# A change to a kernel

A Trainium2 kernel in raw Bass. Each change is traced through the code before it is run; then its result is given, and at the end why.

## The inputs

From the reference program:

~~~python
D_MODEL = 2048
BATCH = 1
SEQ = 256
DEPTH = 2
MIX_WIDTH = D_MODEL
A_HEAD_DIM = 64
A_WIDTH = 3 * D_MODEL // 8
A_Q_HEADS = A_WIDTH // A_HEAD_DIM
A_KV_HEADS = A_Q_HEADS // 3
A_GROUP = A_Q_HEADS // A_KV_HEADS
A_KV_WIDTH = A_KV_HEADS * A_HEAD_DIM
WINDOW = 128
ATTN_BLOCK = 128
ROPE_THETA = 500000.0
ROT_DIM = A_HEAD_DIM // 4
B_WIDTH = D_MODEL // 4
B_CONV_WIDTH = 31
C_HEAD_DIM = 128
C_HEADS = (MIX_WIDTH - A_WIDTH - B_WIDTH) // C_HEAD_DIM
C_WIDTH = C_HEADS * C_HEAD_DIM
C_CONV_WIDTH = 4
CHUNK = 64
EPS = 1e-6
MAX_POS_OFFSET = 4096
COL_SPLITS = (A_WIDTH, A_KV_WIDTH, A_KV_WIDTH, A_WIDTH,
              2 * B_WIDTH, B_WIDTH,
              3 * C_WIDTH, C_HEADS, C_HEADS, C_WIDTH)
IN_COLS = sum(COL_SPLITS)
HEAD_V = 128
N_HEADS_TOTAL = D_MODEL // HEAD_V
DIFF_HEADS = N_HEADS_TOTAL // 2
GLA_HEADS = N_HEADS_TOTAL // 4
RET_HEADS = N_HEADS_TOTAL - DIFF_HEADS - GLA_HEADS
DIFF_QK = HEAD_V // 2
GLA_DK = HEAD_V // 2
GLA_DV = HEAD_V
GLA_TAU = 16.0
def setup_inputs(seed=0):
    out = dict(first_inputs(seed))
    for name, value in second_inputs(seed + 1).items():
        if name != "x":
            out[name + "_2"] = value
    return out
def setup_inputs(seed=0):
    import zlib
    import numpy as np
    out = dict(_drawn_inputs(seed))
    spreads = {}
    factors = {'q_norm_w': 8.0,
     'k_norm_w': 8.0,
     'sinks': 18.779,
     'b_conv_b': 3.23,
     'b_ln_w': 6.011,
     'b_ln_b': 6.714,
     'b_pw_b': 3.665,
     'c_onorm_w': 3.172,
     'gla_gate_b_2': 4.125,
     'head_gain_2': 3.266,
     'ln2_g_2': 3.252,
     'conv_b_2': 3.287,
     'final_g_2': 8.457}
    for name, (base, spread) in spreads.items():
        noise = np.random.default_rng([zlib.crc32(name.encode()), seed]).standard_normal(out[name].shape)
        drawn = base * np.exp(spread * noise) if base else spread * noise
        out[name] = __import__('jax').numpy.asarray(drawn.astype(out[name].dtype))
    for name, factor in factors.items():
        out[name] = (out[name] * factor).astype(out[name].dtype)
    return out
~~~

## The kernel

This version passes the check below. Parts that the changes do not touch are left out, as marked.

~~~python
from contextlib import ExitStack
import math
import numpy as np
import concourse.bass as bass
from concourse import mybir
F32 = mybir.dt.float32
F32R = mybir.dt.float32r
I32 = mybir.dt.int32
ACT = mybir.ActivationFunctionType
ALU = mybir.AluOpType
AX = mybir.AxisListType
MUL, ADD, SUB, MAX, MIN, GE = ALU.mult, ALU.add, ALU.subtract, ALU.max, ALU.min, ALU.is_ge
D, T, IN1, IN2, DFF = 2048, 256, 6668, 6176, 5632
# ... lines 14 to 54 left out
class Steps:
    def __init__(self, sem, names):
        self.sem, self.names = sem, names
# ... lines 58 to 60 left out
    def __call__(self, name):
        assert self.names[self.count] == name, (name, self.names[self.count])
        self.count += 1
        return self.sem, 1
    def at(self, name):
        return self.sem, self.place[name]
class Count:
    def __init__(self, sem):
        self.sem = sem
    def __call__(self):
        return self.sem, 1
    def at(self, n):
        return self.sem, n + 1
# ... lines 74 to 89 left out
def walk(e, chunks):
# ... lines 91 to 127 left out
    for l in range(2):
# ... lines 129 to 131 left out
        for name, _ in C1CH:
# ... lines 133 to 139 left out
    for l in range(2):
# ... lines 141 to 143 left out
        for name, _ in C2CH:
# ... lines 145 to 173 left out
C1CH = [("uba", [(2048, 512)]), ("ubg", [(2560, 512)]), ("ba", [(5888, 12)]), ("qkv0", [(3584, 512)]), ("qkv1", [(4096, 512)]),
        ("qkv2", [(4608, 512)]), ("qa0", [(0, 512)]), ("qa1", [(512, 512)]), ("qkv3", [(5120, 512)]),
        ("qkv4", [(5632, 256), (5900, 256)]), ("zc", [(6156, 512)]), ("va", [(1024, 256), (1792, 256)]),
# ... lines 177 to 183 left out
MERGED = {"1o": [k for _, t in MERGE1 for k in t], "2o": [k for _, t in MERGE2 for k in t]}
# ... lines 185 to 226 left out
def program(nc, a, out):
    with ExitStack() as ctx:
        def sb(name, shape, dt=F32):
            return ctx.enter_context(nc.sbuf_tensor(name, shape, dt))
        def sem(name):
            return ctx.enter_context(nc.semaphore(name))
        def steps(name, names):
            return Steps(sem(name), names)
        def count(name):
            return Count(sem(name))
        T, A, V, G, Y = nc.tensor, nc.scalar, nc.vector, nc.gpsimd, nc.sync
# ... lines 238 to 244 left out
        AR = sb("AR", [128, 16896])
        SM = sb("SM", [128, 768])
        with nc.sbuf_tensor("Zh", [128, 8, 256], F32R) as Zh, nc.sbuf_tensor("Zl", [128, 8, 256], F32R) as Zl:
            pass
        ZA = sb("ZA", [128, 4096])
        ONES = sb("ONES", [128, 128])
        C1 = sb("C1", [128, 1544])
# ... lines 252 to 257 stand in the diff
        ident = C1[:, 0:128]
        UINC = C1[:, 128:256]
        MINC = C1[:, 256:384]
        MS = [C1[:, 384 + 128 * n:512 + 128 * n] for n in range(7)]
        MATT = C1[:, 1280:1536]
        MCAU = C1[:, 1408:1536]
        INVF = C1[:, 1536:1544]
        EPS = SM[:, 766:767]
        def ar(o, *shape, of=AR):
# ... lines 267 to 281 left out
        def bank(b, n=512):
            return PS[:, b, 0:n]
# ... lines 284 to 292 left out
        raw_in = [sem(f"raw_in{i}") for i in range(NRAW)]
        narrow_in = sem("narrow_in")
        raw_at, landed = {}, [0] * NRAW
        for j, (mat, segs, width, row, kp) in enumerate(plan):
# ... lines 297 to 300 left out
                raw_at[j] = narrow_in, 16 * (1 + sum(1 for i in range(j) if plan[i][4] != KP))
        w_hi, w_lo, w_used = count("w_hi"), count("w_lo"), count("w_used")
        x_added = count("x_added")
        p_sq, p_sum, p_rs = count("p_squares"), count("p_sum"), count("p_rstd")
        p_tr, p_gt, p_hi, p_lo = count("p_turned"), count("p_gained"), count("p_hi"), count("p_lo")
# ... lines 306 to 322 stand in the diff
        ea, ep, ed = [], [], []
        for name, _ in C1CH:
            if name in ("qa0", "qa1"):
                ea += [name + ".0", name + ".1"]
            elif name != "ba":
# ... lines 328 to 336 left out
                else:
                    ea += [name + (".cp" if name == "uba" else ".th")]
                    ed += [] if name == "uba" else [name + ".g"]
        e_act, e_pe, e_dve = steps("leave1_act", per_layer(ea)), steps("leave1_pe", per_layer(ep)), steps("leave1_dve", per_layer(ed))
        narrow_names = ["1.0", "1.1", "2.0", "2.1"]
        n_act = steps("narrow_act", [f"{p}.{n}" for p in narrow_names for n in ("copy", "out0", "out1")])
        n_pe = steps("narrow_pe", narrow_names)
# ... lines 344 to 366 left out
        c_act, c_pe, c_dve = steps("c_act", per_layer(ca)), steps("c_pe", per_layer(cp_)), steps("c_dve", per_layer(cd))
        i_lt, i_in, i_out, i_ttm = sem("lt_stored"), sem("base_in"), sem("base_stored"), sem("ttm_in")
        i_pool = steps("base_pool", per_layer(["zero"] + [f"{n}{j}" for j in range(1, 31) for n in ("mul", "add")] + ["one"]))
        b_act = steps("b_act", per_layer(["id0", "id1", "id2", "id3", "sq", "vln", "vrs", "af0", "af1", "af2", "af3", "th",
                                          "pb0", "pb1", "pb2", "pb3"]))
        b_pe = steps("b_pe", per_layer(["mean", "var", "pw0", "pw1"]))
        b_dve = steps("b_dve", per_layer([f"t{j}_{c}" for j in range(30) for c in R4] + ["mu", "cen", "nrm", "si", "out"]))
# ... lines 374 to 393 left out
        a_act, a_pe, a_dve = steps("a_act", per_layer(aa_)), steps("a_pe", per_layer(ap)), steps("a_dve", per_layer(ad))
        fa, fp, fd = [], [], []
        for name, _ in C2CH:
            if name in ("gv", "rv", "dv0", "dv1"):
                fa += [name + ".0", name + ".1"]
            elif name != "ga":
                fa += [name + ".sc0", name + ".sc1"]
                fp += [name + ".tr"]
                fa += [name + ".q", name + ".k0", name + ".k1"] if name == "gqk" else [name + (".th" if name in ("gr", "rg") else ".cp")]
                fd += [name + ".g"] if name in ("gr", "rg") else []
        s_act, s_pe, s_dve = steps("leave2_act", per_layer(fa)), steps("leave2_pe", per_layer(fp)), steps("leave2_dve", per_layer(fd))
# ... lines 405 to 414 left out
        g_act, g_pe, g_dve = steps("gla_act", per_layer(ga_)), steps("gla_pe", per_layer(gp)), steps("gla_dve", per_layer(gd))
# ... lines 416 to 431 left out
        d_act, d_pe, d_dve = steps("diff_act", per_layer(da)), steps("diff_pe", per_layer(dp)), steps("diff_dve", per_layer(dd))
        ra = ["zab", "zexp", "ul"] + [f"e{k}{h}" for h in R4 for k in (1, 2)]
        rp = ["rot0", "rot1"]
        rd = ["z", "u", "c0", "c1", "ur", "cm", "cp", "sp", "lg"] + [f"{n}{h}" for h in R4 for n in ("ge", "le", "ad")]
# ... lines 436 to 440 left out
        r_act, r_pe, r_dve = steps("ret_act", per_layer(ra)), steps("ret_pe", per_layer(rp)), steps("ret_dve", per_layer(rd))
        ups = range(22)
        f_act = steps("up_act", [f"{l}.{c}.{n}" for l in LL for c in ups for n in ("sc0", "sc1", "ct0", "ct1", "ct2", "ct3", "th", "hi")])
        f_pe = steps("up_pe", [f"{l}.{c}.tr" for l in LL for c in ups])
        f_dve = steps("up_dve", [f"{l}.{c}.{n}" for l in LL for c in ups
# ... lines 446 to 448 left out
        def row(lst, src, n):
# ... lines 450 to 452 left out
        for l in LL:
            row(QW, a["q_norm_w"][l], 64)
        for l in LL:
            row(KW, a["k_norm_w"][l], 64)
        for l in LL:
            row(SK, a["sinks"][l], 12)
        for l in LL:
            row(ALG, a["c_a_log"][l], 6)
        for l in LL:
            row(DTB, a["c_dt_bias"][l], 6)
        for l in LL:
            row(LAMP, a["diff_lambda_2"][l].rearrange("a b -> (a b)"), 256)
        for l in LL:
            row(RDL, a["ret_decay_logit_2"][l].rearrange("a b -> (a b)"), 8)
# ... lines 467 to 491 left out
        STAGE = 10752
        def P(key, c=0, n=1):
            return PRM[:, col[key] + c:col[key] + c + n]
        GAIN = [("norm", 0), ("norm", 1), ("ln1", 0), ("ln2", 0), ("ln1", 1), ("ln2", 1)]
        JUNK, NARROW = ar(12288, 512), ar(10240, 256)
# ... lines 497 to 503 stand in the diff
        DT, LT, RV = ar(4608, 12, 128), ar(6144, 12, 128), ar(6144, 12, 128)
        XT, LX = ar(7680, 6, 128), ar(8448, 6, 128)
        KB, AA, TTM = ar(9216, 6, 256), ar(9216, 12, 128), ar(10752, 12, 128)
        NS2 = [ar(9216 + 1024 * i, 1024) for i in (0, 1, 0)]
        NS = [NS2[r // 2][:, 512 * o:512 * o + 512] for r, o in enumerate((0, 1, 1, 0, 0, 1))]
# ... lines 509 to 532 left out
        idb = ident.unsqueeze(1).broadcast_to([128, 4, 128])
# ... lines 534 to 536 left out
        SPZ = [ar(9216 + 1024 * k, 1024) for k in R4]
# ... lines 538 to 565 left out
        def set_free(ch):
# ... lines 567 to 573 left out
            if ch.phase == "2":
                if n in ("gr", "rg"):
                    return s_dve.at(f"{l}.{n}.g")
                return s_act.at(f"{l}.{n}." + ("k1" if n == "gqk" else "1" if n in ("gv", "rv", "dv0", "dv1") else "cp"))
# ... lines 578 to 581 left out
            if n == "qkv4":
                return e_dve.at(f"{l}.{n}.zg")
            return e_act.at(f"{l}.{n}." + ("cp" if n == "uba" else "th")) if n in ("uba", "ubg") else e_dve.at(f"{l}.{n}.g")
# ... lines 585 to 597 left out
        before = {1: chunks["1o", 0, 3], 2: chunks["1o", 1, 3], 3: chunks["2o", 0, 3], 4: chunks["up", 0, 21], 5: chunks["2o", 1, 3]}
        prm_parts, at = [[], []], 0
        for src in prm_rows:
            k, n = 0, src.shape[0]
            while k < n:
                m = min(n - k, 128 - at % 128)
                o = STAGE + 128 * (at // 128)
                prm_parts[at >= 128].append((AR[at % 128:at % 128 + m, o:o + 128], src[k:k + m, :]))
# ... lines 606 to 611 left out
        def pe_program():
# ... lines 613 to 615 left out
            def mm(o, lhs, rhs, start=True, stop=True):
                return T.matmul(o, lhs, rhs, start=start, stop=stop, skip_group_check=True)
# ... lines 618 to 660 left out
            def prepare(r, c):
                if r == 6:
                    return
                if r == 0:
                    for _ in range(2 * c):
                        yield
                    T.wait_ge(x_in[c], 16)
                    if c == 1:
                        T.wait_ge(*u_dve.at("prm0"))
# ... lines 670 to 676 left out
                if r == 0 and c == 0:
                    T.wait_ge(prm0_in, 16 * prm0_loads)
                    tr(PS[:, 7, 0:128], AR[:, STAGE:STAGE + 128]).then_inc(*u_pe("prm0"))
# ... lines 680 to 683 left out
            def set_up():
                for _ in range(8):
                    yield
                T.wait_ge(prm_in, 16 * prm_loads)
                for i, g0 in enumerate((1, 5, 9)):
                    T.wait_ge(*p_gt.at(5 + i))
                    for g in range(g0, min(g0 + 4, groups)):
                        n = min(128, total - 128 * g)
                        o = STAGE + 128 * g
                        ins = tr(PS[:, 5 + i, 128 * (g - g0):128 * (g - g0) + n], AR[0:n, o:o + 128], n)
                    ins.then_inc(*u_pe(f"prm{g0}"))
                    yield
                e.flags.add("prm")
                yield
# ... lines 698 to 707 stand in the diff
                l, n, s = ch.l, ch.name, ch.index % 2
                yield
                T.wait_ge(*act_steps.at(f"{l}.{n}.sc1"))
                for c in R4:
                    for t in R2:
# ... lines 713 to 753 left out
            def mixer_b(l):
# ... lines 755 to 757 left out
                for _ in range(63):
# ... lines 759 to 762 left out
                for c in R4:
                    ins = mm(bank(7, 256), ONES[:, :], ACC[:, c, :], c == 0, c == 3)
# ... lines 765 to 768 left out
                for c in R4:
                    ins = mm(bank(7, 256), ONES[:, :], TB[:, c, :], c == 0, c == 3)
# ... lines 771 to 790 left out
            def mixer_c(l):
# ... lines 792 to 802 left out
                for g in R3:
                    if g == 2:
                        T.wait_ge(*c_dve.at(m("xg")))
                    for p in R4:
                        hh, t = pair_of(g, p)
                        ins = mm(head((5, 6, 4)[g], p), GG[:, t, hh:hh + 1].broadcast_to([128, 128]), UINC)
# ... lines 809 to 816 left out
                for r in range(6):
# ... lines 818 to 822 left out
                    mm(bank(NB[r]), ONES[:, :], NS[r]).then_inc(*c_pe(m(f"nsum{r}")))
                    yield
                yield
                for g in R3:
                    T.wait_ge(*c_act.at(m("nln2")))
                    for p in R4:
                        hh, t = pair_of(g, p)
                        ins = mm(head(4 + g, p), BETA[:, t, hh:hh + 1].broadcast_to([128, 128]), ident)
# ... lines 831 to 857 left out
                for _ in range(15):
# ... lines 859 to 896 left out
                yield from e.until("qkv3", "qkv4")
                for g in R3:
                    T.wait_ge(*c_dve.at(m("iv62")))
                    T.wait_ge(*e_dve.at(f"{l}.qkv4.si"))
# ... lines 901 to 923 left out
                for g in range(4):
                    if g > 0:
                        T.wait_ge(*c_act.at(m(f"hs{g - 1}")))
                        mm(bank(3 + g), ONES[:, :], OSQ[(g - 1) % 2]).then_inc(*c_pe(m(f"hm{g - 1}")))
# ... lines 928 to 1015 left out
            def gla(l):
# ... lines 1017 to 1072 left out
                for g in R2:
                    T.wait_ge(*g_act.at(m(f"gs{g}")))
                    mm(bank(4 + g), ONES[:, :], GSQ[g]).then_inc(*g_pe(m(f"gm{g}")))
                yield
                e.flags.add("gla")
            def diff(l):
# ... lines 1079 to 1081 left out
                for t in range(PLACES):
# ... lines 1083 to 1095 left out
                    if k == 0 and h < 8:
                        T.wait_ge(*s_act.at(f"{l}.dk{h // 4}.cp"))
# ... lines 1098 to 1105 left out
                    for p in R4:
# ... lines 1107 to 1117 left out
                        elif t == OMAT[p]:
                            T.wait_ge(*d_act.at(m(f"os{p}")))
                            mm(bank(5), ONES[:, :], PT[p % 2][:, 1, :]).then_inc(*d_pe(m(f"om{p}")))
# ... lines 1121 to 1123 left out
            def ret(l):
# ... lines 1125 to 1127 left out
                for _ in range(7):
# ... lines 1129 to 1131 left out
                T.wait_ge(*s_act.at(f"{l}.rqk.cp"))
                T.wait_ge(*d_dve.at(m("sb71")))
                for g in R2:
                    mm(bank(6 + g), RO, flat(RQK[:, 2 * g:2 * g + 2, :])).then_inc(*r_pe(m(f"rot{g}")))
                yield
                for g in R2:
# ... lines 1138 to 1157 left out
                    mm(bank(7), ONES[:, :], RSQ).then_inc(*r_pe(m(f"om{g}")))
# ... lines 1159 to 1180 left out
        def act_program():
# ... lines 1182 to 1201 left out
            def prepare(r, c):
                if r == 0:
                    for _ in range(2 * c + 1):
# ... lines 1205 to 1222 left out
                if c == 3:
                    A.wait_ge(*p_sum.at(r))
                    if r == 0:
                        A.wait_ge(*u_dve.at("eps"))
# ... lines 1227 to 1247 left out
            def set_up():
                for _ in range(11):
                    yield
                A.wait_ge(*u_dve.at("clip"))
# ... lines 1252 to 1255 left out
                A.wait_ge(*u_dve.at("ab"))
# ... lines 1257 to 1277 left out
            def tanh_conv(ch, q0, w):
                l, s = ch.l, ch.index % 2
                k = f"{l}.{ch.name}"
                for _ in range(3 if ch.name == "qkv3" else 1):
# ... lines 1282 to 1287 left out
            def leave_first(ch):
# ... lines 1289 to 1301 left out
                turned = [x for x, _ in C1CH if x not in ("ba", "qa0", "qa1")]
# ... lines 1303 to 1311 left out
                yield
                yield
                if l == 0:
                    yield from e.until("prm")
                A.wait_ge(*e_pe.at(k + ".tr"))
# ... lines 1317 to 1323 stand in the diff
                    yield
                elif n == "uba":
                    act(flat(HB), prow(s), ACT.Copy).then_inc(*e_act(k + ".cp"))
                elif n == "ubg":
                    act(TMF, prow(s), ACT.Tanh, scale=0.5).then_inc(*e_act(k + ".th"))
# ... lines 1329 to 1333 left out
            def leave_second(ch):
# ... lines 1335 to 1343 left out
                turned = [x for x, _ in C2CH if x != "ga" and x not in plain]
# ... lines 1345 to 1359 left out
                else:
# ... lines 1361 to 1363 left out
                    act(flat(dst), prow(s), ACT.Copy).then_inc(*s_act(k + ".cp"))
# ... lines 1365 to 1379 left out
            def mixer_b(l):
# ... lines 1381 to 1387 left out
                for _ in range(63):
# ... lines 1389 to 1396 left out
                act(TB[:, 0, :], bank(7, 256), ACT.Ln, bias=EPS, scale=1.0 / 512).then_inc(*b_act(m("vln")))
# ... lines 1398 to 1420 left out
            def mixer_c(l):
# ... lines 1422 to 1426 left out
                if l == 0:
                    A.wait_ge(const_in, 16 * const_loads)
# ... lines 1429 to 1467 left out
                for _ in range(15 + 9):
                    yield
                for g in R3:
                    A.wait_ge(*c_pe.at(m(f"ta{g}")))
                    act(flat(TM[:, 4 * g:4 * g + 4, :]), bank(4 + g), ACT.Copy).then_inc(*c_act(m(f"tm{g}")))
                yield
                for g in R3:
                    A.wait_ge(*c_pe.at(m(f"ia5{g}")))
                    act(flat(AA[:, 4 * g:4 * g + 4, :]), bank(4 + g), ACT.Copy).then_inc(*c_act(m(f"aa5{g}")))
                yield
                yield
                for g in R3:
                    A.wait_ge(*c_pe.at(m(f"tb{g}")))
                    act(flat(TTM[:, 4 * g:4 * g + 4, :]), bank(4 + g), ACT.Copy).then_inc(*c_act(m(f"ttm{g}")))
# ... lines 1482 to 1488 left out
                yield from e.until("qkv3", "qkv4")
                yield
                yield
                for t, step in ((0, "u0"), (1, "u1")):
                    A.wait_ge(*c_pe.at(m(step)))
                    act(U4[:, 0:4, t, :], by128(bank(4 + t)), ACT.Copy).then_inc(*c_act(m(f"ua{t}")))
                    act(U4[:, 4:6, t, :], by128(bank(5 + t, 256)), ACT.Copy).then_inc(*c_act(m(f"ub{t}")))
# ... lines 1496 to 1499 left out
                for g in range(4):
                    if g > 0:
                        A.wait_ge(*c_pe.at(m(f"hm{g - 1}")))
                        act(OSQ[(g - 1) % 2], bank(3 + g), ACT.Ln, bias=EPS, scale=1.0 / 128).then_inc(*c_act(m(f"hl{g - 1}")))
                        A.wait_ge(*c_act.at(m(f"hl{g - 1}")))
                        act(OSQ[(g - 1) % 2], OSQ[(g - 1) % 2], ACT.Exp, scale=-0.5).then_inc(*c_act(m(f"hr{g - 1}")))
                    if g < 3:
# ... lines 1507 to 1509 left out
                        act(OB[g % 2], bank(4 + g), ACT.Copy).then_inc(*c_act(m(f"ho{g}")))
# ... lines 1511 to 1514 left out
            def mixer_a(l):
# ... lines 1516 to 1527 left out
                for _ in range(9):
                    yield
                for c2 in range(5):
                    A.wait_ge(*a_pe.at(m(f"qt{c2}")))
                    act(flat(QT[:, 2 * c2:2 * c2 + 2, :]), bank(7), ACT.Copy).then_inc(*a_act(m(f"qc{c2}")))
# ... lines 1533 to 1535 left out
                for i in range(15):
                    if i == 3:
                        yield from e.until("va")
                    if 0 <= i - 3 < 12:
                        W = 128 + 128 * items[i - 3][0]
                        A.wait_ge(*a_pe.at(m(f"tr{i - 3}")))
                        act(SBUFS[(i - 3) % 4][:, 0:2 * W], bank(6, 2 * W), ACT.Copy).then_inc(*a_act(m(f"tc{i - 3}")))
# ... lines 1543 to 1559 left out
            def gla(l):
# ... lines 1561 to 1568 left out
                z, x, u, _ = SPZ
# ... lines 1570 to 1591 left out
                for g in R2:
                    A.wait_ge(*g_pe.at(m(f"go{g}")))
                    act(GO[g], bank(4 + g), ACT.Copy).then_inc(*g_act(m(f"gh{g}")))
# ... lines 1595 to 1598 left out
                for g in R2:
                    A.wait_ge(*g_pe.at(m(f"gm{g}")))
                    act(GSQ[g], bank(4 + g), ACT.Ln, bias=EPS, scale=1.0 / 128).then_inc(*g_act(m(f"gl{g}")))
# ... lines 1602 to 1605 left out
            def diff(l):
# ... lines 1607 to 1609 left out
                for t in range(PLACES):
# ... lines 1611 to 1622 left out
                    if k == 1 and 2 <= h < 10:
# ... lines 1624 to 1626 left out
                        act(PT[(h - 2) // 2 % 2][:, h % 2, :], bank(4), ACT.Copy).then_inc(*d_act(m(f"pt{h - 2}")))
                    for p in R4:
                        o, sq = PT[p % 2][:, 0, :], PT[p % 2][:, 1, :]
                        if t == PVAT[p] + 1:
                            A.wait_ge(*d_pe.at(m(f"pv{p}")))
                            act(o, bank(5), ACT.Copy).then_inc(*d_act(m(f"oh{p}")))
                            A.wait_ge(*d_act.at(m(f"oh{p}")))
                            act(sq, o, ACT.Square).then_inc(*d_act(m(f"os{p}")))
                        elif t == OMAT[p] + 1:
                            A.wait_ge(*d_pe.at(m(f"om{p}")))
                            act(sq, bank(5), ACT.Ln, bias=EPS, scale=1.0 / 128).then_inc(*d_act(m(f"ol{p}")))
# ... lines 1638 to 1642 left out
            def ret(l):
# ... lines 1644 to 1655 left out
                for hd in R4:
                    if hd > 0:
                        for _ in R3:
# ... lines 1659 to 1671 left out
                for g in R2:
# ... lines 1673 to 1676 left out
                    act(RO_, bank(6), ACT.Copy).then_inc(*r_act(m(f"oh{g}")))
# ... lines 1678 to 1682 left out
                    act(RSQ, bank(7), ACT.Ln, bias=EPS, scale=1.0 / 128).then_inc(*r_act(m(f"ol{g}")))
# ... lines 1684 to 1687 left out
            def leave_up(ch):
                l, c, u = ch.l, ch.name, ch.name % 2
                k = f"{l}.{c}"
                if l == 1 and c == 0:
                    A.dma_start(FG, a["final_g_2"].rearrange("(o n) -> o n", o=1).broadcast_to([128, D])).then_inc(gain_in, 16)
# ... lines 1693 to 1720 left out
        def dve_program():
            e = Engine()
            taken, gained, added = [0], [0], [0]
            tt, ts, stt, cp = V.tensor_tensor, V.tensor_scalar, V.scalar_tensor_tensor, V.tensor_copy
# ... lines 1725 to 1743 left out
            def boot():
                V.memset(EPS, 1e-6).then_inc(*u_dve("eps"))
                V.memset(ONES[:, :], 1.0).then_inc(*u_dve("ones"))
                V.wait_ge(*u_pe.at("prm0"))
                cp(PRM[:, 0:128], PS[:, 7, 0:128]).then_inc(*u_dve("prm0"))
# ... lines 1749 to 1751 left out
            def gain_x(r, c, q, b):
# ... lines 1753 to 1755 left out
                if r == 0:
                    V.wait_ge(*u_dve.at("prm0"))
                gain = P(GAIN[r], k0, 2).unsqueeze(2).broadcast_to([128, 2, 256])
                tt(GT[:, k0:k0 + 2, :], two(PS[:, b, :]), gain, MUL).then_inc(*p_gt())
                gained[0] += 1
            def prepare(r, c):
                if r == 6:
# ... lines 1763 to 1766 left out
                    tt(XN[:, :, o], X[:, :, o], FG[:, o].unsqueeze(1).broadcast_to([128, 2, 512]), MUL).then_inc(*x_gained())
# ... lines 1768 to 1770 left out
                for _ in range(2 * c + 1 if r == 0 else 2):
# ... lines 1772 to 1787 left out
            def set_up():
                for _ in range(8):
                    yield
                for i, g0 in enumerate((1, 5, 9)):
                    n = min(total, 128 * g0 + 512) - 128 * g0
                    V.wait_ge(*u_pe.at(f"prm{g0}"))
                    cp(PRM[:, 128 * g0:128 * g0 + n], PS[:, 5 + i, 0:n]).then_inc(*u_dve(f"prm{g0}"))
                    yield
                V.wait_ge(*u_dve.at("prm9"))
                i = 0
                for l in LL:
                    for key, c, n in (("bcw", 0, 124), ("ccw", 0, 72), ("bpb", 0, 4), ("on", 0, 1), ("hg", 8, 8)):
                        ts(P((key, l), c, n), P((key, l), c, n), 0.5, None, MUL).then_inc(*u_dve(f"half{i}"))
                        i += 1
                PF, ang, kq, ab = SM[:, 0:2], SM[:, 8:24], SM[:, 24:40], SM[:, 40:56]
                V.wait_ge(const_in, 16 * const_loads)
                cp(PF, POS.bitcast(I32)).then_inc(*u_dve("pf"))
                V.wait_ge(*u_dve.at("pf"))
                for t in R2:
                    ts(ang[:, 8 * t:8 * t + 8], INVF, PF[:, t:t + 1], None, MUL).then_inc(*u_dve(f"an{t}"))
                V.wait_ge(*u_dve.at("an1"))
                ts(kq, ang, float(np.float32(1 / (2 * math.pi))), None, MUL).then_inc(*u_dve("kq0"))
                V.wait_ge(*u_dve.at("kq0"))
                ts(kq, kq, 12582912.0, None, ADD).then_inc(*u_dve("kq1"))
                V.wait_ge(*u_dve.at("kq1"))
                ts(kq, kq, -12582912.0, None, ADD).then_inc(*u_dve("kq2"))
# ... lines 1814 to 1816 left out
                for k, part in enumerate((c_a, c_b, c_c)):
                    V.wait_ge(*u_dve.at("kq2" if k == 0 else f"red{k - 1}"))
                    stt(ang, kq, -part, ang, MUL, ADD).then_inc(*u_dve(f"red{k}"))
                lim = 3.1415925
                V.wait_ge(*u_dve.at("red2"))
                ts(ang, ang, lim, -lim, MIN, MAX).then_inc(*u_dve("clip"))
                e.flags.add("prm")
                yield
# ... lines 1825 to 1833 stand in the diff
                yield
                yield
                e.flags.add(ch.name)
            def gate(ch, t0, n, o, act_steps, dve_steps, th, name):
                l, s = ch.l, ch.index % 2
# ... lines 1839 to 1902 left out
            def mixer_b(l):
# ... lines 1904 to 1907 left out
                for j in range(30):
                    d = 30 - j
                    for c in R4:
                        if j == 0:
                            V.wait_ge(*b_act.at(m(f"id{c}")))
                        else:
                            V.wait_ge(*b_dve.at(m(f"t{j - 1}_{c}")))
                        stt(ACC[:, c, d:256], HB[:, c, 0:256 - d], P(("bcw", l), 4 * j + c), ACC[:, c, d:256],
                            MUL, ADD).then_inc(*b_dve(m(f"t{j}_{c}")))
# ... lines 1917 to 1922 left out
                ts(TB[:, 0, :], bank(7, 256), 1.0 / 512, None, MUL).then_inc(*b_dve(m("mu")))
                V.wait_ge(*b_dve.at(m("mu")))
                tt(ACC, ACC, TB[:, 0, :].unsqueeze(1).broadcast_to([128, 4, 256]), SUB).then_inc(*b_dve(m("cen")))
# ... lines 1926 to 1929 left out
                tt(ACC, ACC, TB[:, 0, :].unsqueeze(1).broadcast_to([128, 4, 256]), MUL).then_inc(*b_dve(m("nrm")))
# ... lines 1931 to 1946 left out
            def mixer_c(l):
# ... lines 1948 to 1951 left out
                V.wait_ge(const_in, 16 * const_loads)
                tt(Z, BA[:, :, 6:12], DTB[l].unsqueeze(1).broadcast_to([128, 2, 6]), ADD).then_inc(*c_dve(m("z")))
# ... lines 1954 to 1974 left out
                stt(GG, GG, -1.0, NEA.unsqueeze(1).broadcast_to([128, 2, 6]), MUL, MUL).then_inc(*c_dve(m("g")))
                yield
                V.wait_ge(*c_pe.at(m("gs")))
                cp(GC, PS[:, 4, 0:16].rearrange("p (t n) -> p t n", n=8)[:, :, 0:6]).then_inc(*c_dve(m("gc")))
                V.wait_ge(*c_dve.at(m("gc")))
                tt(XG, PS[:, 4, 16:22], GC[:, 0, :], SUB).then_inc(*c_dve(m("xg")))
# ... lines 1981 to 1987 stand in the diff
                        hh, t = pair_of(g, p)
                        ps = head((5, 6, 4)[g], p)
                        stt(DT[:, 4 * g + p, :], ps, GC[:, t, hh:hh + 1], MINC, SUB, ADD).then_inc(*c_dve(m(f"dt{g}{p}")))
                        if t == 1:
                            ts(XT[:, hh, :], ps, XG[:, hh:hh + 1], None, ADD).then_inc(*c_dve(m(f"xt{g}{p // 2}")))
# ... lines 1993 to 2005 left out
                for g in R3:
                    V.wait_ge(*c_pe.at(m(f"kbm{g}")))
                    V.wait_ge(*c_dve.at(m("nq5")))
                    tt(flat(KB[:, 2 * g:2 * g + 2, :]), flat(Q[:, 6 + 2 * g:8 + 2 * g, :]), bank(4 + g), MUL).then_inc(*c_dve(m(f"kb{g}")))
                    yield
                for g in R3:
# ... lines 2012 to 2015 left out
                    stt(LT[:, 4 * g:4 * g + 4, :], by128(bank(b)), -1.0, dt, MUL, MUL).then_inc(*c_dve(m(f"lt{g}")))
                    V.wait_ge(*c_pe.at(m(f"kq{g}")))
                    V.wait_ge(*c_dve.at(m(f"lt{g}")))
                    tt(dt, by128(bank(b2)), dt, MUL).then_inc(*c_dve(m(f"it{g}")))
                    yield
                for g in R3:
                    pv, xt = by128(bank(4 + g)), XT[:, 2 * g:2 * g + 2, :]
# ... lines 2023 to 2028 left out
                for _ in range(15 + 2):
                    yield
                for g in R3:
                    V.wait_ge(*c_pe.at(m(f"it5{g}")))
                    pred(TM[:, 4 * g:4 * g + 4, :], LOWER.bitcast(I32).unsqueeze(1).broadcast_to([128, 4, 128]),
                         by128(bank(4 + g))).then_inc(*c_dve(m(f"im5{g}")))
# ... lines 2035 to 2037 left out
                for g in R3:
                    V.wait_ge(*c_pe.at(m(f"iu6{g}")))
                    cp(TTM[0:64, 4 * g:4 * g + 4, 64:128], PS[0:64, 4 + g, 0:256].rearrange("p (a b) -> p a b", b=64)).then_inc(*c_dve(m(f"iv6{g}")))
                yield
                yield from e.until("qkv3", "qkv4")
# ... lines 2043 to 2052 left out
                tt(RV4[:, 0:4, 1, :], RV4[:, 0:4, 1, :], by128(bank(6)), SUB).then_inc(*c_dve(m("ra")))
                tt(RV4[:, 4:6, 1, :], RV4[:, 4:6, 1, :], by128(bank(4, 256)), SUB).then_inc(*c_dve(m("rb")))
# ... lines 2055 to 2069 left out
            def mixer_a(l):
# ... lines 2071 to 2079 left out
                for t in R2:
                    qv = QK[:, t, :].rearrange("p (h d) -> p h d", d=64)
                    tt(qv, qv, KSS[:, 16 * t:16 * t + 16].unsqueeze(2).broadcast_to([128, 16, 64]), MUL).then_inc(*a_dve(m(f"qn{t}")))
                    yield
                for t in R2:
# ... lines 2085 to 2087 left out
                    tt(qh, qh, QW[l].unsqueeze(1).broadcast_to([128, 12, 64]), MUL).then_inc(*a_dve(m(f"qw{t}")))
                    tt(kh, kh, KW[l].unsqueeze(1).broadcast_to([128, 4, 64]), MUL).then_inc(*a_dve(m(f"kw{t}")))
                    yield
                V.wait_ge(*u_act.at("cos"))
                for t in R2:
                    hv = QK[:, t, :].rearrange("p (h d) -> p h d", d=64)
                    x1, x2 = hv[:, :, 0:8], hv[:, :, 8:16]
                    cs = COST[:, 8 * t:8 * t + 8].unsqueeze(1).broadcast_to([128, 16, 8])
                    sn = SINT[:, 8 * t:8 * t + 8].unsqueeze(1).broadcast_to([128, 16, 8])
# ... lines 2097 to 2108 left out
                for _ in range(5):
# ... lines 2110 to 2112 left out
                for i in range(15):
                    if i == 3:
                        yield from e.until("va")
                    if i < 12:
# ... lines 2117 to 2119 left out
                        mask = (MATT if t else MCAU).unsqueeze(1).broadcast_to([128, 2, W])
# ... lines 2121 to 2129 left out
                    if 0 <= i - 1 < 12:
# ... lines 2131 to 2137 left out
                        tt(s3, s3, ARS[b].unsqueeze(2).broadcast_to([128, 2, W]), MUL).then_inc(*a_dve(m(f"nm{i - 1}")))
                    if 0 <= i - 3 < 12:
                        t, h0 = items[i - 3]
                        V.wait_ge(*a_pe.at(m(f"pv{i - 3}")))
                        ts(OA[:, h0 // 2, 128 * t:128 * t + 128], bank(7, 128), 0.5, None, MUL).then_inc(*a_dve(m(f"gt{i - 3}")))
# ... lines 2143 to 2153 left out
            def gla(l):
# ... lines 2155 to 2157 left out
                V.wait_ge(const_in, 16 * const_loads)
# ... lines 2159 to 2171 left out
                cp(flat(GAT[0:16, :, :]), PS[0:16, 4, :]).then_inc(*g_dve(m("gatc")))
# ... lines 2173 to 2209 left out
                tt(both, GQ.unsqueeze(1).broadcast_to([128, 2, 512]), DECAY[0], MUL).then_inc(*g_dve(m("qa")))
                V.wait_ge(*g_pe.at(m("dg")))
                blocks = bass.AP(tensor=AT.tensor, offset=AT.offset, ap=[AT.ap[0], [384, 8], [1, 128]])
                stt(blocks, PS[:, 4:6, :].rearrange("p b (x n) -> p (b x) n", n=128), 2.0,
                    ident.unsqueeze(1).broadcast_to([128, 8, 128]), MUL, MUL).then_inc(*g_dve(m("at")))
                V.wait_ge(c2_in, 16 * (l + 1))
                yield
                def grow(d, n):
# ... lines 2218 to 2221 left out
                    tt(run, run, dec.unsqueeze(3).broadcast_to([128, 2, 256 // s, s]), MUL).then_inc(*g_dve(m(f"{('right', 'left')[d]}{n}")))
                for i in range(22):
# ... lines 2224 to 2229 left out
                    for d in R2:
# ... lines 2231 to 2233 left out
                        if n == 7:
                            V.wait_ge(*g_pe.at(m("sc17")))
                            cp(AT[:, :, 384 * d - 256 * d + 128:384 * d - 256 * d + 256],
# ... lines 2237 to 2243 left out
                        pred(into, mask.unsqueeze(1).broadcast_to([128, 8, 64 // s, s]),
# ... lines 2245 to 2260 left out
            def diff(l):
# ... lines 2262 to 2266 left out
                for t in range(PLACES):
# ... lines 2268 to 2282 left out
                    if k in (1, 2) and h < 8:
                        q = k - 1
                        s3, mx = two(SC[h % 2][:, q, :]), MX[h % 2][q]
                        bias = BI[:, h, 128 - 128 * q:384 - 128 * q].unsqueeze(1).broadcast_to([128, 2, 256])
# ... lines 2287 to 2304 left out
            def ret(l):
# ... lines 2306 to 2322 left out
                tt(RC, RC, RE, ADD).then_inc(*r_dve(m("cp")))
                V.wait_ge(*r_dve.at(m("cp")))
# ... lines 2325 to 2328 left out
                for h in R4:
                    for _ in range(4 if h == 0 else 3):
# ... lines 2331 to 2338 left out
                co, si = CO.unsqueeze(1).broadcast_to([128, 2, 256]), SI.unsqueeze(1).broadcast_to([128, 2, 256])
                for g in R2:
                    src = RQK[:, 2 * g:2 * g + 2, :]
                    V.wait_ge(*r_pe.at(m(f"rot{g}")))
                    tt(two(TP[:, g, :]), two(bank(6 + g)), si, MUL).then_inc(*r_dve(m(f"sn{g}")))
# ... lines 2344 to 2403 left out
        def pool_program():
            for dst, src in prm_parts[1]:
                G.dma_start(dst, src).then_inc(prm_in, 16)
            G.dma_start(C1[:, 128:1544], a["c1"][:, 128:1544]).then_inc(const_in, 16)
            G.dma_start(POS.bitcast(I32), a["positions"][0].rearrange("(t p) -> p t", p=128),
                        allow_slow_non_contiguous=True).then_inc(const_in, 16)
            for o, src, n in rowloads:
                G.dma_start(PB[:, o:o + n], src.rearrange("(o n) -> o n", o=1).broadcast_to([128, n])).then_inc(const_in, 16)
            G.dma_start(HOT, a["c4"]).then_inc(hot_in, 16)
            G.dma_start(RB, a["rel_bias_2"]).then_inc(hot_in, 16)
            def narrow(phase, l, name):
                j = chunks[phase, l, name].end
                mat, segs, width, row, kp = plan[j]
                src = mat[128 * row:128 * (row + kp), segs[0][0]:segs[0][0] + width].rearrange("(k p) n -> p k n", p=128)
                G.dma_start(raw_view(j).rearrange("p (k n) -> p k n", k=kp), src).then_inc(narrow_in, 16)
            def base(l):
                def m(s):
                    return f"{l}.{s}"
                G.wait_ge(*c_dve.at(m("lt2")))
                for b in R4:
                    at = slice(32 * b, 32 * b + 32)
                    G.dma_start(lt_scr[12 * b:12 * b + 12].rearrange("p j i -> j p i"), LT[at, :, at]).then_inc(i_lt, 16)
                G.memset(TTM, 0.0).then_inc(*i_pool(m("zero")))
                G.wait_ge(i_lt, 64 * (l + 1))
                G.dma_start(BASE, lt_scr[:, :, :]).then_inc(i_in, 16)
                G.wait_ge(i_in, 16 * (l + 1))
                for j in range(1, 31):
                    n = 31 - j
                    t = BTMP[:, 0:j * n].rearrange("p (c i) -> p c i", i=n)
                    if j > 1:
                        G.wait_ge(*i_pool.at(m(f"add{j - 1}")))
                    G.tensor_tensor(t, BASE[:, 0:j, j:j + 1].broadcast_to([48, j, n]), BASE[:, j:j + 1, j + 1:32].broadcast_to([48, j, n]),
                                    MUL).then_inc(*i_pool(m(f"mul{j}")))
                    G.wait_ge(*i_pool.at(m(f"mul{j}")))
                    G.tensor_tensor(BASE[:, 0:j, j + 1:32], BASE[:, 0:j, j + 1:32], t, ADD).then_inc(*i_pool(m(f"add{j}")))
                G.memset(ZA[0:48, 3072:4096:33], 1.0).then_inc(*i_pool(m("one")))
                G.wait_ge(*i_pool.at(m("one")))
                G.dma_start(base_scr[:, :, :], BASE).then_inc(i_out, 16)
                G.wait_ge(i_out, 16 * (l + 1))
                for b in R4:
                    at = slice(32 * b, 32 * b + 32)
                    G.dma_start(TTM[at, :, at], base_scr[12 * b:12 * b + 12].rearrange("p c i -> c p i")).then_inc(i_ttm, 16)
            for l in LL:
                if l > 0:
                    G.wait_ge(*p_lo.at(8 * l))
# ... lines 2449 to 2457 stand in the diff
            for l in LL:
                G.wait_ge(*p_lo.at(8 * (2 + 2 * l)))
                narrow("2", l, "ga")
                G.wait_ge(*p_sum.at(2 + 2 * l))
                G.dma_start(MB, a["c2"]).then_inc(c2_in, 16)
                for d in R2:
                    G.dma_start(GW[0:16, d, :], a["gla_gate_w_2"][l, d]).then_inc(gate_in, 16)
                    G.dma_start(GW[16:17, d, :], a["gla_gate_b_2"][l, d:d + 1, :]).then_inc(gate_in, 16)
                if l == 0:
                    G.wait_ge(scr_in, 128)
                G.wait_ge(*g_dve.at(f"{l}.pa17"))
                for h in range(8):
                    src = bass.AP(tensor=scr, offset=h * 128 * 512 + 127, ap=[[511, 128], [1, 384]])
                    G.dma_start(BI[:, h, :], src).then_inc(bias_in, 16)
                G.wait_ge(*g_dve.at(f"{l}.gg11"))
                G.dma_start(AR[:, 13568:15360], a["c3"]).then_inc(c3_in, 16)
        def sp_program():
# ... lines 2475 to 2478 left out
            for j, (mat, segs, width, row, kp) in enumerate(plan):
# ... lines 2480 to 2486 left out
                for c0, n in segs:
                    src = mat[128 * row:128 * (row + kp), c0:c0 + n].rearrange("(k p) n -> p k n", p=128)
# ... lines 2489 to 2499 left out
        def _(eng):
            pe_program()
        @block.scalar
        def _(eng):
            act_program()
        @block.vector
        def _(eng):
            dve_program()
        @block.gpsimd
        def _(eng):
            pool_program()
        @block.sync
        def _(eng):
# ... lines 2513 to 2517 left out
def kernel(**inputs):
# ... lines 2519 to 2522 left out
    for name, arr in list(((n, inputs[n]) for n in _INS)) + list(shape_constants().items()):
        arr = np.ascontiguousarray(arr)
        arrays[f"in_{name}"] = arr
        aps[name] = nc.dram_tensor(f"in_{name}", arr.shape, mybir.dt.from_np(arr.dtype), kind="ExternalInput").ap()
    out = nc.dram_tensor("out_0", (1, T, D), F32, kind="ExternalOutput").ap()
# ... lines 2528 to 2530 left out
~~~

## The check

Each version is built for the chip and then run in the instruction-level simulator with its race detector on. The run must end, and the outputs must be finite and agree with the reference within bounds. A version can fail by a data race, a semaphore race, a deadlock, NaN or inf, wrong values, a read of memory that it has not written, or a refusal by the build. The simulator fills memory that was never written with NaN and refuses most reads of bytes that still belong to an earlier tile.

## Change 1, to the kernel above

~~~diff
--- before.py
+++ after.py
@@ -252,6 +252,7 @@
         PRM = sb("PRM", [128, 1258])
         PB = sb("PB", [128, 864])
         PS = ctx.enter_context(nc.psum_tensor("PS", [128, 8, 512], F32))
+        row_scr = nc.dram_tensor("row_scratch", [8, 512], F32, kind="Internal")
         scr = nc.dram_tensor("bias_scratch", [8, 128, 512], F32, kind="Internal")
         lt_scr = nc.dram_tensor("lt_scratch", [48, 32, 32], F32, kind="Internal")
         base_scr = nc.dram_tensor("base_scratch", [48, 32, 32], F32, kind="Internal")
@@ -306,17 +307,17 @@
         m_hi, m_lo = count("merged_hi"), count("merged_lo")
         ident_in, prm0_in, prm_in = sem("ident_in"), sem("prm0_in"), sem("prm_in")
         x_in = [sem(f"x{c}_in") for c in range(4)]
-        const_in, hot_in, scr_in = sem("const_in"), sem("hot_in"), sem("scr_in")
+        const_in, hot_in, scr_in, rows_out = sem("const_in"), sem("hot_in"), sem("scr_in"), sem("rows_stored")
         pw_in, lower_in, c2_in, gate_in, c3_in, bias_in = [sem(n + "_in") for n in ("pw", "lower", "c2", "gate", "c3", "bias")]
         gain_in, stored, x_gained = sem("gain_in"), sem("stored"), count("x_gained")
         p_table, n_dve, n_act2 = count("p_table"), count("normed_dve"), count("normed_act")
         LL = range(2)
         R4, R3, R2 = range(4), range(3), range(2)
-        u_pe = steps("setup_pe", ["prm0", "prm1", "prm5", "prm9"] + [f"row{h}" for h in range(8)])
+        u_pe = steps("setup_pe", ["prm0", "prm1", "prm5", "prm9", "rows"])
         u_act = steps("setup_act", ["sin", "abs", "cos"])
         u_dve = steps("setup_dve", ["eps", "ones", "prm0", "prm1", "prm5", "prm9"] + [f"half{i}" for i in range(10)]
                       + ["pf", "an0", "an1", "kq0", "kq1", "kq2", "red0", "red1", "red2", "clip", "ab"]
-                      + [f"row{h}" for h in range(8)])
+                      + ["rows"])
         def per_layer(names):
             return [f"{l}.{n}" for l in LL for n in names]
         conv4, conv2 = ["qkv0", "qkv1", "qkv2", "qkv3"], ["qkv4"]
@@ -497,7 +498,7 @@
         SS = SM[:, 64:72].rearrange("p (t c) -> p t c", t=2)
         RSTD = SM[:, 72:74]
         HOT, RB = AR[0:32, 4096:4608], AR[0:32, 4608:4616]
-        BIASROW = [AR[:, 5120 + 512 * h:5632 + 512 * h] for h in range(8)]
+        BIASROWS = AR[0:8, 5120:5632]
         lam0 = [0.8 - 0.6 * math.exp(-0.3 * l) for l in LL]
         Q = ar(0, 18, 256)
         TM, UU = ar(0, 12, 128), ar(1536, 12, 128)
@@ -698,10 +699,8 @@
                 yield
                 T.wait_ge(hot_in, 32)
                 T.wait_ge(*u_dve.at("prm9"))
-                for h in range(8):
-                    if h > 1:
-                        T.wait_ge(*u_dve.at(f"row{h - 2}"))
-                    mm(bank(4 + h % 2), RB[:, h:h + 1].broadcast_to([32, 128]), HOT).then_inc(*u_pe(f"row{h}"))
+                mm(PS[0:8, 4, :], RB, HOT).then_inc(*u_pe("rows"))
+                for _ in range(8):
                     yield
                 e.flags.add("set up")
             def leave_turn(ch, act_steps, pe_steps, done):
@@ -1317,7 +1316,7 @@
                 if n in conv4 + conv2:
                     q0, w = 4 * int(n[3]), 4 if n in conv4 else 2
                     if l == 0:
-                        A.wait_ge(*u_dve.at("row7" if n == "qkv4" else "half9"))
+                        A.wait_ge(*u_dve.at("rows" if n == "qkv4" else "half9"))
                     for c in range(w):
                         act(Q[:, q0 + c, :], ptile(s, c), ACT.Copy, scale=P(("ccw", l), 54 + q0 + c)).then_inc(*e_act(f"{k}.k{c}"))
                     e.gens.append(tanh_conv(ch, q0, w))
@@ -1825,9 +1824,10 @@
                 V.wait_ge(*u_act.at("abs"))
                 ts(ab, ab, -1.0, float(np.float32(math.pi / 2)), MUL, ADD).then_inc(*u_dve("ab"))
                 yield
-                for h in range(8):
-                    V.wait_ge(*u_pe.at(f"row{h}"))
-                    cp(BIASROW[h], bank(4 + h % 2)).then_inc(*u_dve(f"row{h}"))
+                yield
+                V.wait_ge(*u_pe.at("rows"))
+                cp(BIASROWS, PS[0:8, 4, :]).then_inc(*u_dve("rows"))
+                for _ in range(7):
                     yield
                 e.flags.add("set up")
             def leave_narrow(ch):
@@ -1981,7 +1981,7 @@
                 yield
                 V.wait_ge(*c_dve.at(m("xg")))
                 if l == 0:
-                    V.wait_ge(scr_in, 128)
+                    V.wait_ge(rows_out, 16)
                 for g in R3:
                     V.wait_ge(*c_pe.at(m(f"dm{g}")))
                     for p in R4:
@@ -2449,9 +2449,13 @@
                 narrow("1", l, "ba")
                 G.dma_start(LOWER, a["c2"][:, 640:768]).then_inc(lower_in, 16)
                 if l == 0:
+                    G.wait_ge(*u_dve.at("rows"))
+                    G.dma_start(row_scr[:, :], BIASROWS).then_inc(rows_out, 16)
+                    G.wait_ge(rows_out, 16)
                     for h in range(8):
-                        G.wait_ge(*u_dve.at(f"row{h}"))
-                        G.dma_start(scr[h], BIASROW[h]).then_inc(scr_in, 16)
+                        if h > 1:
+                            G.wait_ge(scr_in, 16 * (h - 1))
+                        G.dma_start(scr[h], row_scr[h:h + 1, :].broadcast_to([128, 512])).then_inc(scr_in, 16)
                 base(l)
                 G.wait_ge(*c_pe.at(f"{l}.o2"))
                 G.dma_start(PW, a["b_pw_w"][l].rearrange("(c p) n -> p c n", p=128)).then_inc(pw_in, 16)
~~~

### Trace

1. Hunks in order.
 - DRAM tensor `row_scr` [8, 512] F32 added.
 - Semaphore `rows_out` added. `u_pe` and `u_dve` lose `row0`..`row7` and gain one `rows` each.
 - Eight `BIASROW` tiles (AR 5120 to 9215, 128 partitions) become `BIASROWS = AR[0:8, 5120:5632]`.
 - PE: eight matmuls into banks 4 and 5 become one into `PS[0:8, 4, :]`, followed by eight yields.
 - ACT: the wait before qkv4 moves from `row7` to `rows`.
 - DVE set-up: eight copies become one, padded with yields.
 - DVE mixer_c: `scr_in, 128` becomes `rows_out, 16`.
 - Pool: store to `row_scr`, a wait, then eight broadcast DMAs into `scr[h]`, throttled by `scr_in`.

2. PE operands. `mm(PS[0:8, 4, :], RB, HOT)` has stationary `AR[0:32, 4608:4616]` (K=32, M=8) and moving `AR[0:32, 4096:4608]` (N=512). The output is 8 partitions by 512 fp32 = 2048 bytes, one bank, starting at partition 0. Out[h, n] = sum over k of RB[k, h]*HOT[k, n], which is the row that the old broadcast stationary put on all 128 partitions. `T.wait_ge(hot_in, 32)` covers both Pool loads, of 16 each. The operands are legal and written before use.

3. Step names and turns. `Steps.__call__` asserts the order. In `u_pe`, `rows` follows prm0, prm1, prm5 and prm9; in `u_dve` it follows `ab`. The emission places agree. PE formerly yielded once per matmul, eight times; it now yields eight times. DVE formerly yielded eight times in the loop; it now yields once, copies, and yields seven times. The "set up" flag is therefore raised at the same turn, so generator interleaving does not shift.

4. Does the bank 4 copy read unwritten words? DVE waits `u_pe.at("rows")` and reads only `PS[0:8, 4, :]`, exactly the matmul's output. Partitions 8 to 127 are not read. `start=True` clears bits only in bank 4, quadrant 0, by the Trainium skill's PSUM page; the values of other banks are untouched. The next printed bank 4 reader on DVE is `gc`, behind `c_pe` `gs`. The line ordering the `gs` matmul after earlier bank 4 readers is left out, but the last DVE copy from bank 4 (formerly `row6`) now happens earlier in the turns, not later.

5. ACT and HOT. `Q = ar(0, 18, 256)` covers 0 to 4607, so qkv4's channels 16 and 17 overwrite 4096 to 4607, HOT's columns. ACT waits `u_dve.at("rows")`; that copy follows the matmul that reads HOT. The overwrite is ordered.

6. DVE mixer_c overwrite. `DT` is AR 4608 to 6143 and so covers `BIASROWS` (5120 to 5631) and RB (4608 to 4615). The only reader of `BIASROWS` is the Pool DMA into `row_scr`, with `.then_inc(rows_out, 16)`. `V.wait_ge(rows_out, 16)` waits for the full count of the only DMA on that semaphore. The old wait at 128 protected eight tiles that no longer exist; LT at 6144 and XT at 7680 overlap no bias storage now. Weakening the wait closes.

7. Can the new waits form a cycle? Pool waits for `rows`, which needs the PE matmul, which needs `hot_in`, issued earlier by Pool, and `prm9`, whose parts from Pool are issued first in its program. DVE at mixer_c waits on `rows_out`, whose DMA needs only `rows`, already past in DVE order. Pool's `base(0)` comes after the eight broadcasts and waits on DVE's `lt2`, which does not wait on `scr_in` any more. No cycle shows.

8. DRAM contents. `row_scr` is written whole, [8, 512] from [8, 512]. `G.wait_ge(rows_out, 16)` stands before the first read. Each `row_scr[h:h + 1, :].broadcast_to([128, 512])` is a DRAM source with a repeated row; the DMA page of the Trainium skill permits a repeating source. The destination `scr[h]` is [128, 512], a separate plane per h, every element named once. The later skewed reads into `BI` still sit behind `G.wait_ge(scr_in, 128)`, the total of all eight. Data is right by then.

9. Throttle by hand. Each broadcast DMA adds 16 to `scr_in`.
 - h=0: no wait, DMA 0 issued.
 - h=1: no wait, DMA 1 issued. Both are in flight, both on `scr_in`.
 - h=2: `G.wait_ge(scr_in, 16 * (h - 1))` waits for 16.
 - h=4: waits for 48; DMAs 0 to 3 have been issued, total 64. The previous wait proved at most 32 of increments, with DMAs 2 and 3 possibly open.
 - h=7: waits for 96, with seven DMAs issued, total 112.

10. Which increments meet the wait at 16? Is DMA 0's completion the only way? DMA 1 was issued with no wait between, and also adds 16 to the same semaphore. The Trainium skill's DMA page says nothing orders DMAs across the 16 engines, and that with two in flight on one semaphore a wait for 16·(k+1) can pass before DMA k has landed, because the next DMA's engine completions fill the count. So 16 can be reached by DMA 0 alone, DMA 1 alone, or a mixture. The same holds at 32 (DMAs 0, 1, 2), and so on to 96. The shared Pool queue does not close this, since order of issue is not order of completion.

11. Does it matter that no data depends on these intermediate waits? For values, no: each DMA writes its own plane, and the final consumer waits for 128. For the check, which has a class of failure for semaphore races, the ambiguous wait is itself the fault, whether or not data follows it. The other printed Pool semaphores behave differently: `i_lt` is waited at 64·(l+1), all four DMAs of a layer; `const_in` and `hot_in` at their full totals; `i_in` and `i_out` with one DMA in flight. The old code waited for `scr_in` only at 128. The throttle is thus a new kind of wait, at a value short of what has been issued.

12. Weighing. Arithmetic, shapes, aliasing, the weakened mixer_c wait and progress all close. What stays open is `G.wait_ge(scr_in, 16 * (h - 1))`, first reached at h=2 with DMAs 0 and 1 both outstanding on `scr_in`; it is met on every schedule, before any output. The remaining doubt is whether the detector treats DMAs of one Pool queue as completing in order. The forecast is a semaphore race at that wait.

Verdict before the run: it fails with a semaphore race (chance of passing: 25 in 100).

### Result

The version failed with a semaphore race.

~~~text
SemaphoreRace: Pool (I-28437) waits for semaphore $126 scr_in >= 16, which can be met by Pool (I-28434) (incremented it to 16) and also by Pool (I-28435) (incremented it to 32): on hardware the wait may pass after either.
~~~

## Trying a fix

Step 10 found it: I-28434 and I-28435 are the DMAs for h=0 and h=1, both open on `scr_in` when Pool waits for 16 at h=2. Each throttle wait must instead name everything issued before it: 32, 64 and 96, at even h only, which still bounds the open broadcasts at two.

~~~diff
--- before.py
+++ after.py
@@ -2454,6 +2454,6 @@
                     G.wait_ge(rows_out, 16)
                     for h in range(8):
-                        if h > 1:
-                            G.wait_ge(scr_in, 16 * (h - 1))
+                        if h > 1 and h % 2 == 0:
+                            G.wait_ge(scr_in, 16 * h)
                         G.dma_start(scr[h], row_scr[h:h + 1, :].broadcast_to([128, 512])).then_inc(scr_in, 16)
                 base(l)
~~~

At h=2, 4 and 6 exactly 32, 64 and 96 have been issued to `scr_in`, so no subset can meet a wait early, and later DMAs are issued behind it. The final wait for 128 still counts all eight, and no semaphore is added. Every count is reachable, so no deadlock arises. The main risk is a second fault of the change in a part left out, such as bank 4 or AR reuse, hidden by this early stop. Chance of passing: 88 in 100.

The patched version passed the check.

The run confirms that waits for 32, 64 and 96 at even h clear the race, and it reported no second fault; the patched version was not run on a chip. The patch cures the fault and keeps up to two broadcasts open. It gives up the rolling overlap: at even h both of a pair must land before the next is issued. The try's "must instead name everything issued before it" is too strict: two semaphores used in turn, one for even h and one for odd h, would also let each wait stand for known DMAs, and would keep the rolling overlap.

## Why change 1 failed

A wait identifies the DMAs it stands for only when no increment outside its count can help to meet it. The message sets that rule here, and the Trainium skill's DMA page supports it with its account of two DMAs in flight on one semaphore. Before the change, the printed waits on `scr_in` asked for the total of all eight DMAs, so no part of the count was ever relied on.

On a chip the wait may indeed pass early, but nothing reads data on its strength: each DMA writes its own `scr[h]`, and the printed consumer of those planes waits `G.wait_ge(scr_in, 128)`, the full total. In the printed lines only the checker objects.

The trace in hindsight. The forecast was right. Steps 9 and 10 decided it, and both hold.

Step 11 says "The old code waited for `scr_in` only at 128"; both printed waits on it, in DVE `mixer_c` and in Pool, are at 128, so this holds for the printed lines.

Step 4 leaned on a left-out line for the order of `gs` after earlier bank 4 readers. Step 12's doubt, whether the detector takes DMAs of one Pool queue as completing in order, is settled by the message: it does not. The patched version keeps the rest of the change, so the `rows_out` wait and the bank 4 copy passed this check too.

To carry over. When a DMA loop is throttled by partial waits on one shared semaphore, check at each wait that every increment it does not count is ordered after the wait or after the increments it counts. Where the issued DMAs have no such order among them, as here, the value must equal the sum of every increment issued so far: a lag of one DMA leaves more than one that can meet it, even on one queue.
